# RWKV-7 chunk solve: the side work of the five doubling levels (key Gram blocks, value products, key transposes, bonus sums) moved ahead of the inverse loop on PE, DVE and ACT

A Trainium2 kernel in raw Bass, reviewed for correctness before it was run.

## The reference

~~~python
import math
import jax
import jax.numpy as jnp
from jax import lax
import numpy as np
D_MODEL = 1024
BATCH = 1
SEQ = 256
DEPTH = 4
CHUNK = 64
N_MIXERS = 3
N_LAYERS_A = (DEPTH + 2) // 3
N_LAYERS_B = (DEPTH + 1) // 3
N_LAYERS_C = DEPTH // 3
RMS_EPS = 1e-6
N_MOD = 6
D_FF = -(-8 * D_MODEL // (3 * 256)) * 256
M_D_INNER = 2 * D_MODEL
M_HEAD_DIM = 64
M_HEADS = M_D_INNER // M_HEAD_DIM
M_GROUPS = 8
M_D_STATE = 128
M_D_CONV = 4
M_CONV_DIM = M_D_INNER + 2 * M_GROUPS * M_D_STATE
M_D_IN_PROJ = M_D_INNER + M_CONV_DIM + M_HEADS
R_HEAD_DIM = 64
R_HEADS = D_MODEL // R_HEAD_DIM
R_DECAY_LORA = max(32, int(round(1.8 * D_MODEL ** 0.5 / 32)) * 32)
R_AAA_LORA = max(32, int(round(1.8 * D_MODEL ** 0.5 / 32)) * 32)
R_GATE_LORA = max(32, int(round(0.6 * D_MODEL ** 0.8 / 32)) * 32)
R_GN_EPS = 64e-5
F_HEAD_DIM = 64
F_HEADS = D_MODEL // F_HEAD_DIM
Q_BLOCK = 128
kernel_name = 'hybrid_ssd_rwkv7_fox_adaln_trunk'
def rms_norm(x, w, eps=RMS_EPS):
    xf = x.astype(jnp.float32)
    y = xf * lax.rsqrt(jnp.mean(xf * xf, axis=-1, keepdims=True) + eps)
    return (y * w.astype(jnp.float32)).astype(x.dtype)
def causal_depthwise_conv(u, w, b):
    k = w.shape[0]
    out = lax.conv_general_dilated(
        u, w[:, None, :], window_strides=(1,), padding=[(k - 1, 0)],
        dimension_numbers=('NWC', 'WIO', 'NWC'), feature_group_count=u.shape[-1])
    return out + b
def segsum(a):
    t = a.shape[-1]
    a_rep = jnp.broadcast_to(a[..., None], a.shape + (t,))
    a_rep = jnp.where(jnp.tril(jnp.ones((t, t), bool), -1), a_rep, 0.0)
    ss = jnp.cumsum(a_rep, axis=-2)
    return jnp.where(jnp.tril(jnp.ones((t, t), bool)), ss, -jnp.inf)
def ssd_chunked(x, dt, A, Bm, Cm):
    b, s, h, p = x.shape
    g, n = Bm.shape[-2:]
    j = h // g
    nc = s // CHUNK
    xd = (x.astype(jnp.float32) * dt[..., None]).reshape(b, nc, CHUNK, g, j, p)
    a = (dt * A).reshape(b, nc, CHUNK, g, j).transpose(0, 3, 4, 1, 2)
    Bc = Bm.astype(jnp.float32).reshape(b, nc, CHUNK, g, n)
    Cc = Cm.astype(jnp.float32).reshape(b, nc, CHUNK, g, n)
    a_cs = jnp.cumsum(a, axis=-1)
    Lmat = jnp.exp(segsum(a))
    scores = jnp.einsum('bclgn,bcmgn->bgclm', Cc, Bc)
    y_diag = jnp.einsum('bgclm,bgjclm,bcmgjp->bclgjp', scores, Lmat, xd)
    decay_states = jnp.exp(a_cs[..., -1:] - a_cs)
    states = jnp.einsum('bclgn,bgjcl,bclgjp->bcgjpn', Bc, decay_states, xd)
    chunk_decay = jnp.exp(a_cs[..., -1])
    def step(carry, inp):
        st, dec = inp
        return carry * dec[..., None, None] + st, carry
    init = jnp.zeros((b, g, j, p, n), jnp.float32)
    _, prev = lax.scan(step, init, (jnp.moveaxis(states, 1, 0), jnp.moveaxis(chunk_decay, -1, 0)))
    prev = jnp.moveaxis(prev, 0, 1)
    y_off = jnp.einsum('bclgn,bcgjpn,bgjcl->bclgjp', Cc, prev, jnp.exp(a_cs))
    return (y_diag + y_off).reshape(b, s, h, p).astype(x.dtype)
def mamba2_mixer(h, in_w, conv_w, conv_b, dt_bias, A_log, d_skip, norm_w, out_w):
    b, s, _ = h.shape
    zxbcdt = h @ in_w
    z, xbc, dt = jnp.split(zxbcdt, [M_D_INNER, M_D_INNER + M_CONV_DIM], axis=-1)
    xbc = jax.nn.silu(causal_depthwise_conv(xbc, conv_w, conv_b))
    xs, Bm, Cm = jnp.split(xbc, [M_D_INNER, M_D_INNER + M_GROUPS * M_D_STATE], axis=-1)
    xs = xs.reshape(b, s, M_HEADS, M_HEAD_DIM)
    Bm = Bm.reshape(b, s, M_GROUPS, M_D_STATE)
    Cm = Cm.reshape(b, s, M_GROUPS, M_D_STATE)
    dt = jax.nn.softplus((dt + dt_bias).astype(jnp.float32))
    A = -jnp.exp(A_log.astype(jnp.float32))
    y = ssd_chunked(xs, dt, A, Bm, Cm) + xs * d_skip[:, None]
    yg = (y.reshape(b, s, M_D_INNER) * jax.nn.silu(z)).reshape(b, s, M_GROUPS, -1)
    yg = rms_norm(yg, norm_w.reshape(M_GROUPS, -1)).reshape(b, s, M_D_INNER)
    return yg @ out_w
def rwkv7_mixer(h, mix, w_rkv, w0, w1, w2, a0, a1, a2, g1, g2, k_k, k_a, r_k, lnx_w, lnx_b, out_w):
    b, s, d = h.shape
    f32 = jnp.float32
    dx = jnp.pad(h, ((0, 0), (1, 0), (0, 0)))[:, :-1] - h
    xs = h[None] + dx[None] * mix[:, None, None, :]
    r, k, v = jnp.einsum('nbsd,nde->nbse', xs[:3], w_rkv)
    w_log = -jax.nn.softplus(-(w0 + jnp.tanh(xs[3] @ w1) @ w2)) - 0.5
    decay = jnp.exp(-jnp.exp(w_log.astype(f32)))
    a = jax.nn.sigmoid(a0 + (xs[4] @ a1) @ a2)
    g = jax.nn.sigmoid(xs[5] @ g1) @ g2
    def heads(t):
        return t.reshape(b, s, R_HEADS, R_HEAD_DIM).astype(f32)
    kk = heads(k * k_k)
    kk = kk / jnp.maximum(jnp.linalg.norm(kk, axis=-1, keepdims=True), 1e-12)
    k = k * (1 + (a - 1) * k_a)
    rh, kh, vh, ah, wh = heads(r), heads(k), heads(v), heads(a), heads(decay)
    def step(state, inp):
        r_t, w_t, k_t, v_t, kk_t, bb_t = inp
        sa = jnp.einsum('bhij,bhj->bhi', state, -kk_t)
        state = (state * w_t[:, :, None, :] + sa[..., None] * bb_t[:, :, None, :]
                 + v_t[..., None] * k_t[:, :, None, :])
        return state, jnp.einsum('bhij,bhj->bhi', state, r_t)
    tm = lambda t: jnp.moveaxis(t, 1, 0)
    s0 = jnp.zeros((b, R_HEADS, R_HEAD_DIM, R_HEAD_DIM), f32)
    _, y = lax.scan(step, s0, (tm(rh), tm(wh), tm(kh), tm(vh), tm(kk), tm(kk * ah)))
    y = jnp.moveaxis(y, 0, 1)
    mu = jnp.mean(y, axis=-1, keepdims=True)
    var = jnp.mean(jnp.square(y - mu), axis=-1, keepdims=True)
    y = ((y - mu) * lax.rsqrt(var + R_GN_EPS)).reshape(b, s, d) * lnx_w + lnx_b
    bonus = jnp.sum(rh * kh * r_k, axis=-1, keepdims=True) * vh
    y = (y + bonus.reshape(b, s, d)).astype(h.dtype)
    return (y * g) @ out_w
def fox_mixer(h, qkvf_w, fgate_b, q_norm_w, k_norm_w, out_w):
    b, s, d = h.shape
    proj = h @ qkvf_w
    q, k, v, f = jnp.split(proj, [d, 2 * d, 3 * d], axis=-1)
    q = rms_norm(q.reshape(b, s, F_HEADS, F_HEAD_DIM), q_norm_w).transpose(0, 2, 1, 3)
    k = rms_norm(k.reshape(b, s, F_HEADS, F_HEAD_DIM), k_norm_w).transpose(0, 2, 1, 3)
    v = v.reshape(b, s, F_HEADS, F_HEAD_DIM).transpose(0, 2, 1, 3)
    log_f = jax.nn.log_sigmoid((f + fgate_b).astype(jnp.float32))
    cum = jnp.cumsum(log_f, axis=1).transpose(0, 2, 1)
    scale = F_HEAD_DIM ** -0.5
    outs = []
    for qb in range(s // Q_BLOCK):
        q0 = qb * Q_BLOCK
        kend = q0 + Q_BLOCK
        logits = jnp.einsum('bhqd,bhkd->bhqk', q[:, :, q0:kend], k[:, :, :kend]).astype(jnp.float32) * scale
        logits = logits + cum[:, :, q0:kend, None] - cum[:, :, None, :kend]
        mask = (q0 + jnp.arange(Q_BLOCK))[:, None] >= jnp.arange(kend)[None, :]
        p = jax.nn.softmax(jnp.where(mask, logits, -jnp.inf), axis=-1)
        outs.append(jnp.einsum('bhqk,bhkd->bhqd', p.astype(v.dtype), v[:, :, :kend]))
    o = jnp.concatenate(outs, axis=2).transpose(0, 2, 1, 3).reshape(b, s, d)
    return o @ out_w
def swiglu_ffn(h, w1, w3, w2):
    return (jax.nn.silu(h @ w1) * (h @ w3)) @ w2
def setup_inputs(seed: int = 0) -> dict:
    key = jax.random.key(seed)
    keys = jax.random.split(key, 48)
    counter = [0]
    f32 = jnp.float32
    def nk():
        counter[0] += 1
        return keys[counter[0] - 1]
    def nrm(shape, scale):
        return jax.random.normal(nk(), shape, f32) * scale
    def unif(shape, lo, hi):
        return jax.random.uniform(nk(), shape, f32, lo, hi)
    D = D_MODEL
    na, nb, nc = N_LAYERS_A, N_LAYERS_B, N_LAYERS_C
    inv = lambda n: n ** -0.5
    x = nrm((BATCH, SEQ, D), 1.0)
    c = nrm((BATCH, D), 1.0)
    ada_w = nrm((DEPTH, D, N_MOD * D), 0.1 * inv(D))
    ada_b = nrm((DEPTH, N_MOD * D), 0.02)
    norm1_w = 1.0 + nrm((DEPTH, D), 0.02)
    norm2_w = 1.0 + nrm((DEPTH, D), 0.02)
    ffn_w1 = nrm((DEPTH, D, D_FF), inv(D))
    ffn_w3 = nrm((DEPTH, D, D_FF), inv(D))
    ffn_w2 = nrm((DEPTH, D_FF, D), inv(D_FF))
    m_in_w = nrm((na, D, M_D_IN_PROJ), inv(D))
    m_conv_w = nrm((na, M_D_CONV, M_CONV_DIM), inv(M_D_CONV))
    m_conv_b = nrm((na, M_CONV_DIM), 0.02)
    dt0 = jnp.exp(unif((na, M_HEADS), math.log(1e-3), math.log(1e-1)))
    m_dt_bias = dt0 + jnp.log(-jnp.expm1(-dt0))
    m_A_log = jnp.log(unif((na, M_HEADS), 1.0, 16.0))
    m_D = 1.0 + nrm((na, M_HEADS), 0.1)
    m_norm_w = 1.0 + nrm((na, M_D_INNER), 0.02)
    m_out_w = nrm((na, M_D_INNER, D), inv(M_D_INNER))
    r_mix = unif((nb, 6, D), 0.0, 1.0)
    r_w_rkv = nrm((nb, 3, D, D), inv(D))
    r_w0 = unif((nb, D), -6.0, 1.0)
    r_w1 = nrm((nb, D, R_DECAY_LORA), inv(D))
    r_w2 = nrm((nb, R_DECAY_LORA, D), 0.5 * inv(R_DECAY_LORA))
    r_a0 = nrm((nb, D), 0.1)
    r_a1 = nrm((nb, D, R_AAA_LORA), inv(D))
    r_a2 = nrm((nb, R_AAA_LORA, D), 0.5 * inv(R_AAA_LORA))
    r_g1 = nrm((nb, D, R_GATE_LORA), inv(D))
    r_g2 = nrm((nb, R_GATE_LORA, D), inv(R_GATE_LORA))
    r_k_k = 0.85 + nrm((nb, D), 0.02)
    r_k_a = 1.0 + nrm((nb, D), 0.02)
    r_r_k = nrm((nb, R_HEADS, R_HEAD_DIM), 0.1)
    r_lnx_w = 1.0 + nrm((nb, D), 0.02)
    r_lnx_b = nrm((nb, D), 0.02)
    r_out_w = nrm((nb, D, D), inv(D))
    f_qkvf_w = nrm((nc, D, 3 * D + F_HEADS), inv(D))
    f_fgate_b = unif((nc, F_HEADS), 1.0, 5.0)
    f_q_norm_w = 1.0 + nrm((nc, F_HEAD_DIM), 0.02)
    f_k_norm_w = 1.0 + nrm((nc, F_HEAD_DIM), 0.02)
    f_out_w = nrm((nc, D, D), inv(D))
    return {
        'x': x, 'c': c, 'ada_w': ada_w, 'ada_b': ada_b,
        'norm1_w': norm1_w, 'norm2_w': norm2_w,
        'ffn_w1': ffn_w1, 'ffn_w3': ffn_w3, 'ffn_w2': ffn_w2,
        'm_in_w': m_in_w, 'm_conv_w': m_conv_w, 'm_conv_b': m_conv_b,
        'm_dt_bias': m_dt_bias, 'm_A_log': m_A_log, 'm_D': m_D,
        'm_norm_w': m_norm_w, 'm_out_w': m_out_w,
        'r_mix': r_mix, 'r_w_rkv': r_w_rkv, 'r_w0': r_w0, 'r_w1': r_w1, 'r_w2': r_w2,
        'r_a0': r_a0, 'r_a1': r_a1, 'r_a2': r_a2, 'r_g1': r_g1, 'r_g2': r_g2,
        'r_k_k': r_k_k, 'r_k_a': r_k_a, 'r_r_k': r_r_k,
        'r_lnx_w': r_lnx_w, 'r_lnx_b': r_lnx_b, 'r_out_w': r_out_w,
        'f_qkvf_w': f_qkvf_w, 'f_fgate_b': f_fgate_b,
        'f_q_norm_w': f_q_norm_w, 'f_k_norm_w': f_k_norm_w, 'f_out_w': f_out_w,
    }
def reference(x, c, ada_w, ada_b, norm1_w, norm2_w, ffn_w1, ffn_w3, ffn_w2,
              m_in_w, m_conv_w, m_conv_b, m_dt_bias, m_A_log, m_D, m_norm_w, m_out_w,
              r_mix, r_w_rkv, r_w0, r_w1, r_w2, r_a0, r_a1, r_a2, r_g1, r_g2,
              r_k_k, r_k_a, r_r_k, r_lnx_w, r_lnx_b, r_out_w,
              f_qkvf_w, f_fgate_b, f_q_norm_w, f_k_norm_w, f_out_w):
    cond = jax.nn.silu(c)
    ia = ib = ic = 0
    for i in range(DEPTH):
        mod = (cond @ ada_w[i] + ada_b[i])[:, None, :]
        sh1, sc1, gt1, sh2, sc2, gt2 = jnp.split(mod, N_MOD, axis=-1)
        h = rms_norm(x, norm1_w[i]) * (1 + sc1) + sh1
        kind = i % N_MIXERS
        if kind == 0:
            y = mamba2_mixer(h, m_in_w[ia], m_conv_w[ia], m_conv_b[ia], m_dt_bias[ia],
                             m_A_log[ia], m_D[ia], m_norm_w[ia], m_out_w[ia])
            ia += 1
        elif kind == 1:
            y = rwkv7_mixer(h, r_mix[ib], r_w_rkv[ib], r_w0[ib], r_w1[ib], r_w2[ib],
                            r_a0[ib], r_a1[ib], r_a2[ib], r_g1[ib], r_g2[ib],
                            r_k_k[ib], r_k_a[ib], r_r_k[ib], r_lnx_w[ib], r_lnx_b[ib], r_out_w[ib])
            ib += 1
        else:
            y = fox_mixer(h, f_qkvf_w[ic], f_fgate_b[ic], f_q_norm_w[ic], f_k_norm_w[ic], f_out_w[ic])
            ic += 1
        x = x + (1 + gt1) * y
        h = rms_norm(x, norm2_w[i]) * (1 + sc2) + sh2
        x = x + (1 + gt2) * swiglu_ffn(h, ffn_w1[i], ffn_w3[i], ffn_w2[i])
    return x
_drawn_inputs = setup_inputs
def setup_inputs(seed=0):
    import zlib
    import numpy as np
    out = dict(_drawn_inputs(seed))
    spreads = {}
    factors = {'r_w1': 4.009,
     'r_w2': 4.121,
     'r_a0': 2.889,
     'r_k_k': 8.0,
     'r_k_a': 4.964,
     'r_lnx_w': 6.085,
     'r_lnx_b': 5.798,
     'f_q_norm_w': 8.0,
     'f_k_norm_w': 8.0}
    for name, (base, spread) in spreads.items():
        noise = np.random.default_rng([zlib.crc32(name.encode()), seed]).standard_normal(out[name].shape)
        drawn = base * np.exp(spread * noise) if base else spread * noise
        out[name] = jnp.asarray(drawn.astype(out[name].dtype))
    for name, factor in factors.items():
        out[name] = (out[name] * factor).astype(out[name].dtype)
    return out
~~~

## The kernel before

This version passed the check below.

Parts that the change does not touch are left out, as marked.

~~~python
from contextlib import ExitStack
import math
import numpy as np
import concourse.bass as bass
from concourse import mybir
ALU = mybir.AluOpType
ACT = mybir.ActivationFunctionType
AX = mybir.AxisListType
F32 = mybir.dt.float32
F32R = mybir.dt.float32r
P = 128
D = 1024
S = 256
DEPTH = 4
KD = D // P
TT = S // P
NB = 512
DFF = 2816
KF = DFF // P
M_IN = 2048
M_KT = M_IN // P
M_XBC = 4096
M_G = 8
M_H = 32
HD = 64
R_H = 16
LORA = 64
LORA_G = 160
CH = 64
NC = S // CH
EPS = 1e-6
R_GN_EPS = 64e-5
E_HALF = math.exp(-0.5)
UNIT = 1024
SLOT = 2 * UNIT
RING = 4
UNITS = 5
NADA = 24
EARLY = 4
WOVEN = 4
REFILL = (5, 9, 13, 17, 21, 26)
BEFORE_SUMS = max(EARLY + 1, WOVEN + 2)
MIXER_REDUCED = {8: 2, 10: 3, 13: 4}
NEG = -1e30
VECTORS = [("c", KD), ("norm1_w", 4 * KD), ("norm2_w", 4 * KD), ("m_conv_w", 256), ("m_conv_b", 64),
           ("m_norm_w", 32), ("r_mix", 48), ("r_w0", 8), ("r_a0", 8), ("r_k_k", 8), ("r_k_a", 8),
           ("r_r_k", 8), ("r_lnx_w", 8), ("r_lnx_b", 8), ("ada_b", 192)]
COL = {}
# ... lines 49 to 52 left out
NVEC = _at
NVT = -(-NVEC // P)
N_ROWS = 1
VEC_LAYOUT = {"c": "a d -> (a d)", "ada_b": "a d -> (a d)", "norm1_w": "a d -> (a d)", "norm2_w": "a d -> (a d)", "m_conv_w": "a b d -> (a b d)",
# ... lines 57 to 69 left out
def trunk(nc, t, out):
    with ExitStack() as ctx:
        def sb(name, shape):
            return ctx.enter_context(nc.sbuf_tensor(name, shape, F32))
        def sem(name):
            return ctx.enter_context(nc.semaphore(name))
        base = -(-nc.sbuf_base // 32) * 32
        ARENA = 25600
# ... lines 78 to 96 left out
        ident_r = ctx.enter_context(nc.sbuf_tensor("ident_r", [P, P], F32R))
        neg_r = ctx.enter_context(nc.sbuf_tensor("neg_r", [P, P], F32R))
        sel_r = ctx.enter_context(nc.sbuf_tensor("sel_r", [P, M_H], F32R))
# ... lines 100 to 113 left out
        w_hi = ctx.enter_context(nc.sbuf_tensor("w_hi", [P, UNITS, UNIT], F32R))
        w_lo = ctx.enter_context(nc.sbuf_tensor("w_lo", [P, UNITS, UNIT], F32R))
        assert nc.sbuf_base == w_base + 4 * 2 * UNITS * UNIT
        wn_hi = ctx.enter_context(nc.sbuf_tensor("wn_hi", [P, KD, M_H], F32R))
        wn_lo = ctx.enter_context(nc.sbuf_tensor("wn_lo", [P, KD, M_H], F32R))
# ... lines 119 to 128 left out
        psum_acc = [ctx.enter_context(nc.psum_tensor(f"psum_acc{i}", [P, NB], F32)) for i in range(4)]
        psum_act = [ctx.enter_context(nc.psum_tensor(f"psum_act{i}", [P, NB], F32)) for i in range(2)]
        psum_dve = [ctx.enter_context(nc.psum_tensor(f"psum_dve{i}", [P, NB], F32)) for i in range(2)]
        def carve(off, *dims):
# ... lines 133 to 135 left out
            if len(dims) == 2:
                v = v.rearrange("p (a b) -> p a b", a=dims[0])
            elif len(dims) == 3:
                v = v.rearrange("p (a b c) -> p a b c", a=dims[0], b=dims[1])
            elif len(dims) == 4:
                v = v.rearrange("p (a b c d) -> p a b c d", a=dims[0], b=dims[1], c=dims[2])
            return v
# ... lines 143 to 174 left out
        NE = 2 * R_H
# ... lines 176 to 188 left out
        r_bt = arena[:, 0:2048].rearrange("p (t d) -> p t d", t=TT)
        r_kt = arena[:, 4096:6144].rearrange("p (t d) -> p t d", t=TT)
        r_xsR, r_xsV = carve(19456, KD, S), carve(21504, KD, S)
        r_hgS = sb("r_hgS", [P, 2, S])
# ... lines 193 to 267 left out
        for l in range(DEPTH):
            if l % 3 == 0:
# ... lines 270 to 276 left out
                for i in range(8):
                    load_down(split, ("mout", o), t["m_out_w"][o], i)
                    if l == 0 and 3 <= i < 7:
                        load_ada(0, 13 + i)
            elif l % 3 == 1:
                for i in range(2):
                    load_cols(add, ("rkv", 1, i), t["r_w_rkv"][0, 1], i * 256)
# ... lines 284 to 327 left out
        def _(pe):
# ... lines 329 to 594 left out
            def mamba(o):
# ... lines 596 to 605 left out
                def weave(steps):
                    for at in range(place["step"], place["step"] + steps):
# ... lines 608 to 612 left out
                        if k == KD - 1 and u == 0:
                            unit_read(last)
                        elif k == KD - 1:
                            last.then_inc(woven_full, 1)
                            unit_release.append((woven_full, WOVEN * o + g + 1))
# ... lines 618 to 775 left out
            def rwkv():
# ... lines 777 to 853 left out
                def half(i):
                    return slice(64 * i, 64 * i + 64)
                def tokens(c):
                    return slice(c * CH, (c + 1) * CH)
                def gram(who, pair, lh, rh):
                    b, last = open_two(who), [None, None]
                    for e in range(8):
                        k, tt = 4 * pair + e // 2, e % 2
                        for q in range(2):
                            for par in range(2):
                                c = tokens(2 * tt + par)
                                last[q] = mm(b[q][half(par), e * CH:(e + 1) * CH], lh[half(q), k, c], rh[half(q), k, c])
                    return close_two(who, *last)
                def each(who, pair, lh, rh):
                    b, last = open_two(who), [None, None]
                    for turn in range(2):
                        for e in range(8):
                            for s in range(2):
                                pr = half(turn ^ s)
                                E = 8 * (2 * pair + s) + e
                                last[s] = mm(b[s][pr, e * CH:(e + 1) * CH], lh[pr, E, :], rh(pr, E))
                    return close_two(who, *last)
                def both(pair, lh):
                    n = jobs["aux"]
                    pe.wait_ge(aux_free, n)
                    for e in range(8):
                        k, tt = 4 * pair + e // 2, e % 2
                        for q in range(2):
                            b = psum_acc[(n + 2 * (e // 4) + q) % 4]
                            for par in range(2):
                                c = tokens(2 * tt + par)
                                o = b[half(par), e % 4 * P:(e % 4 + 1) * P].rearrange("p (a d) -> p a d", a=2)
                                last = mm(o, lh[half(q), k, c], r_key_query[half(q), :, k * S + c.start:k * S + c.stop])
                            if e % 4 == 3:
                                close_aux(last)
                def value(pr, E):
                    h = 2 * (4 * (E // 16) + E % 8 // 2) + E // 8 % 2
                    return r_vt[pr, E % 2, h * HD:(h + 1) * HD]
                pe.wait_ge(acc_free, 4 * count["down"])
                grown, N_read, P_read, X_read = {}, {}, {}, {}
                def product(lv, pair):
                    if lv == 1:
                        read_out("act", N_read[pair])
                        pe.wait_ge(inverse_ready, 2 * pair + 2)
                    else:
                        pe.wait_ge(aux_free, grown[pair])
                    b, last = open_two("dve"), [None, None]
                    for i in range(8):
                        for odd in range(2):
                            E = 16 * pair + 2 * i + odd
                            for h in range(2):
                                last[h] = mm(b[h][half(odd), i * CH:(i + 1) * CH], r_N[half(h), E, :], r_Z[half(h), E, :])
                    P_read[pair] = close_two("dve", *last)
                    for s in range(2):
                        b = open_bank("act")
                        for m in range(4):
                            E = 8 * (2 * pair + s) + 2 * m
                            last = tr(b[:, m * P:(m + 1) * P], r_Z[:, E:E + 2, :].rearrange("p e d -> p (e d)"))
                        X_read[pair] = close_bank("act", last)
                def grow(lv, pair):
                    read_out("dve", P_read[pair])
                    read_out("act", X_read[pair])
                    b, last = open_two("aux"), [None, None]
                    for i in range(8):
                        for h in range(2):
                            for odd in range(2):
                                last[odd] = mm(b[odd][half(h), i * CH:(i + 1) * CH], r_X[half(odd), 16 * pair + 2 * i + h, :],
                                               r_P[half(odd), 16 * pair + 8 * h + i, :])
                    grown[pair] = close_two("aux", *last)
                def beside(lv):
                    if lv < 3:
                        both(lv - 1, Ki)
                    elif lv == 3:
                        each("act", 0, r_before, value)
                        each("act", 1, r_before, value)
                    else:
                        turned(r_k if lv == 4 else r_s)
                        bonus(2 * lv - 8)
                        bonus(2 * lv - 7)
                pe.wait_ge(r_v2p, 2)
                both(0, Bi)
                N_read[0] = gram("act", 0, KKd, Bi)
                turned(r_v)
                both(1, Bi)
                N_read[1] = gram("act", 1, KKd, Bi)
                turned(r_xsA)
                for lv in range(1, 6):
                    product(lv, 0)
                    product(lv, 1)
                    beside(lv)
                    grow(lv, 0)
                    grow(lv, 1)
                note("chunks")
                for pair in range(2):
                    pe.wait_ge(aux_free, grown[pair])
                    for hf, who in enumerate(("act", "dve")):
                        b, last = open_two(who), [None, None]
                        for turn in range(2):
                            for e in range(4):
                                for s in range(2):
                                    pr = half(turn ^ s)
                                    E = 8 * (2 * pair + s) + 4 * hf + e
                                    last[s] = mm(b[s][pr, e * P:(e + 1) * P], r_Z[pr, E, :], r_KU[pr, E, :, :].rearrange("p a d -> p (a d)"))
                        close_two(who, *last)
                mark["solved"] = jobs["dve"]
                all_read_out()
                def chunk_round(banks, chunks, *terms):
                    last = [None, None]
                    for k in range(KD):
                        for n, (lh, rh) in enumerate(terms):
                            for s, c in enumerate(chunks):
                                tt, pr = c // 2, half(c % 2)
                                for q in range(2):
                                    h = 2 * k + q
                                    last[s] = mm(banks[s][half(q), k * HD:(k + 1) * HD], lh(pr, h, tt), rh(pr, h, tt),
                                                 n == 0, n == len(terms) - 1)
                    return last
                def by_head(v):
                    return lambda pr, h, tt: v[pr, tt, h * HD:(h + 1) * HD]
                def by_entry(v):
                    return lambda pr, h, tt: v[pr, 16 * (h // 8) + 8 * (h % 2) + 2 * (h % 8 // 2) + tt, :]
                G, H = by_entry(r_GH[:, :, 0, :]), by_entry(r_GH[:, :, 1, :])
                states = (by_head(r_bt), H), (by_head(r_kt), by_head(r_vt))
                first = jobs["aux"] + 1
                close_two("aux", *chunk_round(open_two("aux"), (0, 1), *states))
                turned = close_two("dve", *chunk_round(open_two("dve"), (2, 1), (G, by_head(r_bt))))
                close_aux(chunk_round((open_aux(),), (2,), *states)[0])
                close_two("dve", *chunk_round(open_two("dve"), (2, 1), (G, by_entry(r_Arb))))
                def carry(c):
                    b = open_aux()
                    for q in range(2):
                        for k in range(KD):
                            last = mm(b[half(q), k * HD:(k + 1) * HD], r_T[c][half(q), k, :], r_St[c][half(q), k, :])
                    return close_aux(last)
                inner = (H, by_entry(r_Arb)), (by_head(r_vt), by_entry(r_upto))
                pe.wait_ge(aux_free, first)
                read_out("dve", turned)
                second = carry(1)
                close_two("act", *chunk_round(open_two("act"), (0, 1), *inner))
                pe.wait_ge(aux_free, second)
                third = carry(2)
                close_two("act", *chunk_round(open_two("act"), (2, 3), *inner))
                b = open_bank("dve")
                close_bank("dve", chunk_round((b,), (3,), (G, by_entry(r_Arb)))[0])
                shifted = jobs["dve"]
                def outer(banks, chunks):
                    last = [None, None]
                    for turn in range(2):
                        for k in range(KD):
                            for s, c in enumerate(chunks):
                                qr = half(turn ^ s)
                                last[s] = mm(banks[s][qr, k * HD:(k + 1) * HD], r_St[c][qr, k, :], Rd[qr, k, tokens(c)])
                    return last
                read_out("dve", shifted - 1)
                close_two("dve", *outer(open_two("dve"), (1, 2)))
                pe.wait_ge(aux_free, third)
                read_out("dve", shifted)
                b = open_bank("dve")
                close_bank("dve", outer((b,), (3,))[0])
                pe.wait_ge(aux_free, jobs["aux"])
                note("gn")
                all_read_out()
                for j in range(4):
                    b = open_bank("dve")
# ... lines 1018 to 1059 left out
            for l in range(DEPTH):
                if l % 3 == 0:
                    mamba(l // 3)
                elif l % 3 == 1:
                    rwkv()
                else:
# ... lines 1066 to 1068 left out
        def _(dve):
            V = nc.vector
# ... lines 1071 to 1121 left out
            def stream(until):
                if not rwkv_done[0]:
                    until = min(until, before_rwkv)
                while at["load"] < len(loads):
                    n = at["load"]
                    if n in unit_of:
# ... lines 1128 to 1139 left out
                        release[n] = (split_ready, unit_of[n] + 2)
                    elif keys[n][0] == "ada":
                        if u_next(n) >= until:
                            return
# ... lines 1144 to 1379 left out
            def rwkv():
# ... lines 1381 to 1400 left out
                    tell(mixed(1, r_xsB, k), xk_ready)
                inputs(3, r_xsA)
                inputs(4, r_xsR)
                inputs(5, r_xsV)
                key_out(0)
                key_out(1)
                dve.wait_ge(act_full, m0 + 2)
                inputs(0, r_xsR)
                dve.wait_ge(act_full, m0 + 3)
                inputs(2, r_xsV)
                key_scaled(0)
                key_scaled(1)
                dve.wait_ge(act_free, m0 + 11)
                for k in range(KD):
                    tell(V.tensor_tensor_scan(r_dx[:, k, :], rs, r_s[:, k, :], 0.0, ALU.mult, ALU.add))
                tell(V.tensor_tensor(r_s[:, :, :], r_dx[:, :, :], r_s[:, :, :], ALU.subtract), r_v2a)
                for j in (2, 3):
                    key_out(j)
                    key_scaled(j)
                dve.wait_ge(r_a2v, 5)
                tell(V.tensor_scalar(flat(r_xsB), flat(r_xsB), 1e-12, None, ALU.max))
                tell(V.reciprocal(flat(r_xsB), flat(r_xsB)))
                tell(V.tensor_tensor(flat(r_xsA), flat(r_xsA), flat(r_xsB), ALU.mult))
                tell(V.scalar_tensor_tensor(out=r_xsB[:, :, :], in0=r_a[:, :, :], scalar=-1.0, in1=wide("r_k_a", 0), op0=ALU.add, op1=ALU.mult))
                tell(V.scalar_tensor_tensor(out=flat(r_k), in0=flat(r_xsB), scalar=1.0, in1=flat(r_k), op0=ALU.add, op1=ALU.mult), r_v2a)
                tell(V.scalar_tensor_tensor(out=flat(r_s), in0=flat(r_xsA), scalar=-1.0, in1=flat(r_s), op0=ALU.mult, op1=ALU.mult))
                tell(V.tensor_tensor(flat(r_xsA), flat(r_xsA), flat(r_a), ALU.mult))
                dve.wait_ge(r_a2v, 6)
                tell(V.tensor_tensor(flat(r_xsA), flat(r_xsA), flat(r_xsB), ALU.mult))
                tell(V.tensor_tensor(flat(r_a), flat(r_r), flat(r_k), ALU.mult))
                tell(V.tensor_tensor(r_a[:, :, :], r_a[:, :, :], wide("r_r_k", 0), ALU.mult), r_v2p)
                tell(V.tensor_tensor(flat(r_k), flat(r_k), flat(r_xsB), ALU.mult))
                dve.wait_ge(r_a2v, 7)
                tell(V.tensor_copy(pend[:, :, :], r_dx[:, :, CH - 1:S:CH]))
                tell(V.tensor_tensor(flat(r_r), flat(r_r), flat(r_dx), ALU.mult), r_v2p)
                def bonus(j):
                    b = take_aux()
                    v = flat(r_v[:, 2 * j:2 * j + 2, :])
                    give_aux(V.tensor_tensor(v, v, b[:, :], ALU.mult))
                def unit(v, u):
                    return v[:, 8 * u:8 * u + 8, :]
                def blocks(b, n=8):
                    return b[:, :].rearrange("p (e d) -> p e d", e=n)
                def every(m, n=8):
                    return m.unsqueeze(1).broadcast_to([P, n, CH])
                def both(pair, near, near_mask, far):
                    for i in range(2):
                        for q in range(2):
                            b = take_aux()[:, :].rearrange("p (e a d) -> p e a d", e=4, a=2)
                            E = slice(8 * (2 * pair + q) + 4 * i, 8 * (2 * pair + q) + 4 * i + 4)
                            tell(V.tensor_tensor(near[:, E, :], b[:, :, 0, :], every(near_mask, 4), ALU.mult))
                            give_aux(V.tensor_tensor(far[:, E, :], b[:, :, 1, :], every(upto_c[:, :], 4), ALU.mult))
                def first_inverses(pair):
                    both(pair, r_Z, level[:, 0, :], r_Arb)
                    for u in (2 * pair, 2 * pair + 1):
                        tell(V.tensor_tensor(unit(r_Z, u), unit(r_Z, u), every(eye_c[:, :]), ALU.add), inverse_ready)
                def product(lv, pair):
                    for h in range(2):
                        b = take()
                        give(V.tensor_tensor(unit(r_P, 2 * pair + h), blocks(b), every(level[:, lv, :]), ALU.mult))
                def grow(pair):
                    for odd in range(2):
                        b = take_aux()
                        v = r_Z[:, 16 * pair + odd:16 * pair + 16:2, :]
                        give_aux(V.tensor_tensor(v, v, blocks(b), ALU.add))
                def beside(lv):
                    if lv < 3:
                        both(lv - 1, r_before, before_c[:, :], r_upto)
                    elif lv > 3:
                        bonus(2 * lv - 8)
                        bonus(2 * lv - 7)
                first_inverses(0)
                first_inverses(1)
                for lv in range(1, 6):
                    product(lv, 0)
                    product(lv, 1)
                    beside(lv)
                    grow(0)
                    grow(1)
                def ending(c):
                    return pend[:, :, c:c + 1].broadcast_to([P, KD, HD])
                for pair in range(2):
                    for u in (2 * pair, 2 * pair + 1):
                        b = take()
                        give(V.tensor_copy(r_GH[:, 8 * u + 4:8 * u + 8, :, :], b[:, :].rearrange("p (e a d) -> p e a d", e=4, a=2)))
                for c, dst in ((0, r_St[1]), (1, r_F1)):
                    b = take_aux()
                    give_aux(V.tensor_tensor(dst[:, :, :], blocks(b), ending(c), ALU.mult))
                for c in (2, 1):
                    b = take()
                    give(V.tensor_tensor(r_T[c][:, :, :], blocks(b), every(eye_c[:, :]), ALU.add))
                b = take_aux()
                give_aux(V.tensor_tensor(r_F2[:, :, :], blocks(b), ending(2), ALU.mult))
                def shifted(c):
                    b = take()
                    cs = slice(c * CH, (c + 1) * CH)
                    give(V.tensor_tensor(r_r[:, :, cs], r_r[:, :, cs], blocks(b), ALU.add))
                shifted(2)
                shifted(1)
                rwkv_done[0] = True
                for c, rest in ((1, r_F1), (2, r_F2)):
                    stream(rout0 + c)
                    b = take_aux()
                    tell(V.tensor_tensor(r_St[c + 1][:, :, :], blocks(b), ending(c), ALU.mult))
                    give_aux(V.tensor_tensor(r_St[c + 1][:, :, :], r_St[c + 1][:, :, :], rest[:, :, :], ALU.add))
                shifted(3)
                stream(rout0 + 3)
                for c in range(1, NC):
                    b = take()
                    cs = slice(c * CH, (c + 1) * CH)
                    dve.wait_ge(act_free, mark["chunks"][0] + 4 + c + 1)
                    give(V.tensor_tensor(r_k[:, :, cs], r_k[:, :, cs], blocks(b), ALU.add))
                for j in range(4):
                    b = take()
                    v = flat(r_k[:, 2 * j:2 * j + 2, :])
                    give(V.scalar_tensor_tensor(out=v, in0=b[:, :], scalar=-1.0 / HD, in1=v, op0=ALU.mult, op1=ALU.add))
                    if j < 2:
                        stream(rout0 + 4 + j)
                def low(j):
                    v = slice(2 * j, 2 * j + 2)
                    dve.wait_ge(ry_hi_ready, j + 1)
                    tell(V.tensor_tensor(flat(ry_lo[:, v, :]), flat(r_k[:, v, :]), flat(ry_hi[:, v, :]).bitcast(F32), ALU.subtract), ry_split, hold=False)
                for j in range(4):
                    dve.wait_ge(r_a2v, 8 + j)
                    v = flat(r_k[:, 2 * j:2 * j + 2, :])
                    tell(V.tensor_tensor(v, v, flat(r_dx[:, 2 * j:2 * j + 2, :]), ALU.mult))
                    for u in range(2):
                        k = 2 * j + u
                        tell(V.tensor_scalar(r_k[:, k, :], r_k[:, k, :], col("r_lnx_w", k), col("r_lnx_b", k), ALU.mult, ALU.add))
                    tell(V.tensor_tensor(v, v, flat(r_v[:, 2 * j:2 * j + 2, :]), ALU.add))
                    b = take()
                    give(V.tensor_tensor(v, v, b[:, :], ALU.mult))
                    if j:
                        low(j - 1)
                low(3)
                stream(rout0 + KD + UNITS - 3)
            dve.wait_ge(masks_ready, 1)
            for rounded, exact in ((ident_r, ident[:, :]), (neg_r, neg[:, 0:P]), (sel_r, sel[:, :])):
                tell(V.tensor_copy(rounded[:, :], exact), selectors_ready)
            dve.wait_ge(cond_ready, 1)
            for i in range(8):
                next_part()
                if i == 3:
                    split_narrow(1, M_H)
                if i == 6:
                    dve.wait_ge(vcol_ready, 1)
                    reduced_part(0, 0, False)
            stream(1)
            reduced_part(0, 1, False)
            stream(2)
            for l in range(DEPTH):
# ... lines 1552 to 1554 left out
                if l % 3 == 0:
                    mamba(l // 3)
                elif l % 3 == 1:
                    rwkv()
                else:
# ... lines 1560 to 1568 left out
        def _(act):
            A = nc.scalar.activation
# ... lines 1571 to 1798 left out
                            if p >= 4:
                                act.wait_ge(dve_full, d0 + p - 3)
                            give(A(fpT[:, h % 4, :], b[:, 0:384], ACT.Copy))
                stream(first_unit("fout", 0) + KD + UNITS - 2)
            def rwkv():
                b = take()
                give(A(r_hid[0:64, 0, :], b[0:64, 0:S], ACT.Tanh))
                b = take()
                give(A(r_hid[64:128, 0, :], b[64:128, 0:S], ACT.Copy))
                b = take()
                tell(A(r_hgS[:, 0, :], b[:, 0:S], ACT.Sigmoid))
                give(A(r_hgS[0:32, 1, :], b[0:32, S:2 * S], ACT.Sigmoid))
                for j in range(4):
                    for dst, w in ((r_s, "r_w0"), (r_a, "r_a0")):
                        b = take()
                        for u in range(2):
                            k = 2 * j + u
                            ins = A(dst[:, k, :], b[:, u * S:(u + 1) * S], ACT.Sigmoid, bias=col(w, k))
                            give(ins) if u else tell(ins)
                def features(dst, j):
                    b = take()
                    give(A(flat(dst[:, 2 * j:2 * j + 2, :]), b[:, :], ACT.Copy))
                def tokens(dst):
                    for j in range(4):
                        b = take()
                        give(A(dst[:, :, 256 * j:256 * j + 256], b[:, :].rearrange("p (t d) -> p t d", t=TT), ACT.Copy))
                log_exp_table()
                act.wait_ge(r_v2a, 1)
                tell(A(flat(r_s), flat(r_s), ACT.Exp, scale=-E_HALF), r_a2v)
                for j in range(4):
                    act.wait_ge(k_scaled, j + 1)
                    if j == 0:
                        act.wait_ge(dve_free, mark["kproj"][1] + 4)
                    tell(A(flat(r_xsB[:, 2 * j:2 * j + 2, :]), flat(r_xsA[:, 2 * j:2 * j + 2, :]), ACT.Square), r_a2p)
                features(r_r, 0)
                features(r_r, 1)
                for j in range(4):
                    b = take()
                    give(A(flat(r_xsB[:, 2 * j:2 * j + 2, :]), b[:, :], ACT.Sqrt))
                    tell(A(small[:, 6:7], epsc[:, 2:3], ACT.Copy), r_a2v)
                log_exp_table()
                features(r_r, 2)
                features(r_r, 3)
                act.wait_ge(r_v2a, 2)
                tell(A(flat(r_xsB), flat(r_dx), ACT.Exp, scale=E_HALF), r_a2v)
                tell(A(flat(r_dx), flat(r_dx), ACT.Exp, scale=-E_HALF), r_a2v)
                for j in range(4):
                    features(r_v, j)
                def blocks(b):
                    return b[:, :].rearrange("p (e d) -> p e d", e=8)
                def powers(pair):
                    for u in (2 * pair, 2 * pair + 1):
                        b = take()
                        give(A(r_N[:, 8 * u:8 * u + 8, :], blocks(b), ACT.Copy))
                def inverse_turned():
                    for u in range(4):
                        b = take()
                        give(A(r_X[:, 8 * u:8 * u + 8, :], blocks(b), ACT.Copy))
                def before_values(pair):
                    for u in (2 * pair, 2 * pair + 1):
                        b = take()
                        give(A(r_KU[:, 8 * u:8 * u + 8, 1, :], blocks(b), ACT.Copy))
                def key_tokens():
                    for j in range(4):
                        b = take()
                        for q in range(2):
                            E = 16 * (j // 2) + 8 * q + 4 * (j % 2)
                            ins = A(r_KU[:, E:E + 4, 0, :].rearrange("p (k t) d -> p t k d", t=TT),
                                    b[:, :].rearrange("p (t k q d) -> p q t k d", t=TT, k=2, q=2)[:, q], ACT.Copy)
                            give(ins) if q else tell(ins)
                powers(0)
                tokens(r_vt)
                powers(1)
                tokens(r_bt)
                for lv in range(1, 6):
                    inverse_turned()
                    if lv == 3:
                        before_values(0)
                        before_values(1)
                    elif lv == 4:
                        tokens(r_kt)
                    elif lv == 5:
                        key_tokens()
                for u in range(4):
                    b = take()
                    give(A(r_GH[:, 8 * u:8 * u + 4, :, :], b[:, :].rearrange("p (e a d) -> p e a d", e=4, a=2), ACT.Copy))
                act.wait_ge(dve_full, mark["solved"])
                rwkv_done[0] = True
                stream(rout0 + 2)
                for c in range(NC):
                    b = take()
                    give(A(r_k[:, :, c * CH:(c + 1) * CH], blocks(b), ACT.Copy))
                    if c % 2:
                        stream(rout0 + 3 + c // 2)
                stream(rout0 + UNITS)
                for j in range(4):
                    act.wait_ge(dve_free, mark["gn"][1] + j + 1)
                    tell(A(flat(r_dx[:, 2 * j:2 * j + 2, :]), flat(r_k[:, 2 * j:2 * j + 2, :]), ACT.Square), r_a2p)
                for j in range(4):
                    b = take()
                    v = flat(r_dx[:, 2 * j:2 * j + 2, :])
                    give(A(v, b[:, :], ACT.Ln, scale=1.0 / HD, bias=epsc[:, 1:2]))
                    tell(A(v, v, ACT.Exp, scale=-0.5), r_a2v)
                for j in range(4):
                    act.wait_ge(dve_free, mark["gate"] + j + 1)
                    v = slice(2 * j, 2 * j + 2)
                    tell(A(flat(ry_hi[:, v, :]), flat(r_k[:, v, :]), ACT.Copy), ry_hi_ready)
                stream(rout0 + KD + UNITS - 2)
            b = take()
            tell(A(vcol[:, 0:KD], b[:, 0:KD], ACT.Silu), cond_ready)
            give(A(small[:, 7:8], vcol[:, 0:1], ACT.Copy))
            for name, r, m, p0, tile in vector_parts()[1:]:
                src = t[name].rearrange(VEC_LAYOUT[name]).rearrange("(r p) -> r p", p=P)
                act.dma_start(vrow[p0:p0 + m, tile, :], src[r:r + m, :]).then_inc(vec_landed, 16)
            log_exp_table()
            for dst, src in (
                    (rowb[:, 64:128], t["m_A_log"].rearrange("a h -> (a h)").partition_broadcast(P)),):
                act.dma_start(dst, src).then_inc(row_landed, 16)
            act.dma_start(rowb[:, 144:208], t["m_D"].rearrange("a h -> (a h)").partition_broadcast(P)).then_inc(d_landed, 16)
            for dst, src in (
                    (qkw[0:64, 0:1], t["f_q_norm_w"].rearrange("a h -> h a")), (qkw[64:128, 0:1], t["f_q_norm_w"].rearrange("a h -> h a")),
                    (qkw[0:64, 1:2], t["f_k_norm_w"].rearrange("a h -> h a")), (qkw[64:128, 1:2], t["f_k_norm_w"].rearrange("a h -> h a"))):
                with nc.allow_non_contiguous_dma(reason="a few columns"):
                    act.dma_start(dst, src).then_inc(qkw_landed, 16)
            for dst, src in (
                    (nbias[0:M_H, 0:2], t["m_dt_bias"].rearrange("a h -> h a")),
                    (nbias[0:R_H, 2:3], t["f_fgate_b"].rearrange("a h -> h a"))):
                with nc.allow_non_contiguous_dma(reason="a few columns"):
                    act.dma_start(dst, src).then_inc(nbias_landed, 16)
            for v in range(NVT):
                b = take()
                r = min(P, NVEC - v * P)
                r0 = 0 if v else KD
                give(A(vcol[:, v * P + r0:v * P + r], b[:, r0:r], ACT.Copy))
            tell(A(small[:, 7:8], vcol[:, 0:1], ACT.Copy), vcol_ready)
            for j in range(4):
                b = take()
                give(A(flat(x[:, 2 * j:2 * j + 2, :]), b[:, :], ACT.Copy))
            act.wait_ge(consts, 1)
            for l in range(DEPTH):
                norm(l, 0)
                if l % 3 == 0:
                    mamba(l // 3)
                elif l % 3 == 1:
                    rwkv()
                else:
                    fox()
                norm(l, 1)
                ffn(l)
            for j in (0, 2):
                b = take()
                give(A(x_rows[:, :, 2 * j * P:(2 * j + 2) * P], b[:, :].rearrange("p (t d) -> p t d", t=TT), ACT.Copy))
                tell(A(small[:, 0:1], epsc[:, 2:3], ACT.Copy), rows_act)
        @block.gpsimd
        def _(pool):
            G = nc.gpsimd
            n = [0]
# ... lines 1956 to 2028 left out
_OUTS = [((1, S, D), 'float32')]
def kernel(**inputs):
# ... lines 2031 to 2036 left out
    for name in inputs:
        a = _np.ascontiguousarray(inputs[name])
        arrays[f"in_{name}_dram"] = a
        args[name] = nc.dram_tensor(f"in_{name}_dram", a.shape, _mybir.dt.from_np(a.dtype), kind="ExternalInput").ap()
    outs = []
    for i, (shape, dtype) in enumerate(_OUTS):
        dt = _mybir.dt.from_np(_np.dtype(dtype))
        outs.append(nc.dram_tensor(f"out_{i}_dram", shape, dt, kind="ExternalOutput").ap())
# ... lines 2045 to 2048 left out
~~~

## The change

The RWKV layer builds its per-chunk triangular inverse in five product/grow levels and used to slot one piece of independent work, `beside(lv)`, into each level. This version runs all five `beside` steps first, in their old order, and then runs the levels back to back. PE, DVE and ACT are reordered alike so that each PSUM bank family still sees jobs in one agreed order. The inverse loop is then a plain product/grow chain, with `r_before`, `r_upto`, `r_KU`, `r_kt` and the bonus already prepared.

~~~diff
--- before.py
+++ after.py
@@ -937,11 +937,12 @@
                 both(1, Bi)
                 N_read[1] = gram("act", 1, KKd, Bi)
                 turned(r_xsA)
                 for lv in range(1, 6):
+                    beside(lv)
+                for lv in range(1, 6):
                     product(lv, 0)
                     product(lv, 1)
-                    beside(lv)
                     grow(lv, 0)
                     grow(lv, 1)
                 note("chunks")
                 for pair in range(2):
@@ -1471,11 +1472,12 @@
                         bonus(2 * lv - 7)
                 first_inverses(0)
                 first_inverses(1)
                 for lv in range(1, 6):
+                    beside(lv)
+                for lv in range(1, 6):
                     product(lv, 0)
                     product(lv, 1)
-                    beside(lv)
                     grow(0)
                     grow(1)
                 def ending(c):
                     return pend[:, :, c:c + 1].broadcast_to([P, KD, HD])
@@ -1869,17 +1871,14 @@
                 powers(0)
                 tokens(r_vt)
                 powers(1)
                 tokens(r_bt)
+                before_values(0)
+                before_values(1)
+                tokens(r_kt)
+                key_tokens()
                 for lv in range(1, 6):
                     inverse_turned()
-                    if lv == 3:
-                        before_values(0)
-                        before_values(1)
-                    elif lv == 4:
-                        tokens(r_kt)
-                    elif lv == 5:
-                        key_tokens()
                 for u in range(4):
                     b = take()
                     give(A(r_GH[:, 8 * u:8 * u + 4, :, :], b[:, :].rearrange("p (e a d) -> p e a d", e=4, a=2), ACT.Copy))
                 act.wait_ge(dve_full, mark["solved"])
~~~

## The check

The check is the build for the chip, then a run in the instruction-level simulator with its race detector on. The run must end, and the outputs must be finite and agree with the reference within bounds. The ways it can end:

A. it passes
B. a data race: two accesses to the same memory (SBUF, PSUM or DRAM) that nothing orders, a PSUM bank conflict among them
C. a semaphore race: a wait that different increments can meet, or an increment or clear that is not ordered with a wait and can change what the wait sees
D. deadlock or hang: instructions wait on each other for ever, whether the build finds the cycle, the simulator stops, or the run times out
E. NaN or inf turns up in an output or on the way
F. wrong values: finite, but they differ from the reference by more than the check allows
G. a read of memory that was never written or still holds another tile's data, or an access out of bounds
H. the build refuses the kernel: no space, an operand or instruction that the hardware rules do not allow, or a check of the builder such as low-precision accumulation
I. the chip stops the program with an error

## The review, before the run

The risk in such a move is a dependency that was carried by a wait inside the loop. The job order of each PSUM family comes first, then each buffer.

**aux banks (`psum_acc`, PE to DVE).** PE now issues `both(0,Bi)`, `both(1,Bi)`, `both(0,Ki)`, `both(1,Ki)`, four bonuses, then the grows. DVE takes `first_inverses(0)`, `first_inverses(1)`, `both(0, r_before…)`, `both(1, …)`, four bonuses, then the grows. The orders agree. Bank order inside `both` also agrees: half outer, `q` inner.

**act banks (PE to ACT).** PE's order is gram 2, `turned(r_v)` 4, gram 2, `turned(r_xsA)` 4, `each` 2+2, `turned(r_k)` 4, `turned(r_s)` 4, then 4 per level. ACT's order is `powers`, `tokens(r_vt)`, `powers`, `tokens(r_bt)`, `before_values` twice, `tokens(r_kt)`, `key_tokens`, then `inverse_turned`. These agree. Totals at `note("chunks")` and `mark["solved"]` are unchanged.

**dve banks and deadlock.** Only the products use the dve banks here, in unchanged order. `read_out("act", N_read[pair])` and the `inverse_ready` waits at level 1 refer to earlier work. No engine waits on something that now lies behind it.

**Inputs of the moved work.** `pe.wait_ge(r_v2p, 2)` precedes everything and follows DVE's last writes to the key and query operands. DVE's in-place bonus on `r_v` follows PE's bonus job, which follows `turned(r_v)`. `r_vt`, read through `value`, is complete if `open_two("act")` frees both act banks, because that means every earlier ACT read-out is done.

**r_N, r_P, r_X, r_Z.** Their chain of `P_read`, `X_read` and `grown` waits is untouched.

**r_before (DVE writes, PE reads).** DVE writes it in `both`: `tell(V.tensor_tensor(near[:, E, :], …))`, followed by `give_aux` on the far half. PE reads it in `each("act", pair, r_before, value)`.

In the old loop `each` stood at level 3, after `product(3, ·)`. That product executed `pe.wait_ge(aux_free, grown[pair])` with `grown` from level 2. Those grow jobs come after `both(1, Ki)` in aux order, so the wait covered every write of `r_before`. `each` itself never mentions `aux_free`; `open_two("act")` concerns the act banks.

With n0 as the aux count at `both(0, Bi)`, the new order gives:
- `both(0, Ki)` is jobs n0+9 to n0+12 and fills `r_before` entries 0–15.
- `both(1, Ki)` first waits for `aux_free >= n0+12`. `each("act", 0, …)`, which reads entries 0–15, is therefore ordered.
- `both(1, Ki)` is jobs n0+13 to n0+16, and DVE fills entries 16–31 from them.
- `each("act", 1, …)` reads entries 16–31 (`E = 8 * (2 * pair + s) + e`). It needs `aux_free >= n0+16`, but PE executes no aux wait after the n0+12 one.

The next aux wait on PE is in the first bonus, after `turned(r_k)`. No path through ACT helps. `each` 1 waits only for ACT's read-out of earlier act jobs, and ACT's sequence from `powers(0)` to `before_values` shows only PSUM takes, with no wait on DVE.

DVE's eight masked multiplies for pair 1 can still be running, or not begun, when PE loads these entries as the stationary operand. PE and DVE are independent instruction streams, so nothing but a semaphore orders them. Issue distance, the 32 matmuls of `each` 0, is not an ordering.

If the read wins, stale arena content enters `r_KU[..., 1, :]` for heads 8–15. A race detector should report the pair before any output comparison.

**Arena aliases.** `r_kt` and `r_KU` are now written earlier, and not all carve offsets are visible. What the old code kept live across the levels cannot overlap them. Buffers that died before level 3 are released by PE program order behind its `r_v2p` wait, so this looks safe.

**Numerics and build.** The operations, shapes and dtypes are the same.

The least trusted place is `each("act", 1, r_before, value)` directly behind `both(1, Ki)`.

A 7%, B 82%, C 1%, D 2%, E 2%, F 3%, G 2%, H 1%, I 0%.

Forecast: B

## The result

The version failed with a data race.

~~~text
RaceCondition: Single-core race (core 0)
READ(r_before_64) without proper synchronization with prior op WRITE(r_before_64) which is DVE instruction #740, but this READ is only synchronized with DVE instructions through #739.
Prior Instruction I-16569 : DVE TensorTensor wait:S[aux_bank_full]>=13 out=[dt.float32@r_before_64_set+1024:[[2048, 128], [1, 256]]] in=[dt.float32@psum_acc0_set:[[512, 128], [128, 4], [1, 64]], dt.float32@before_c_set:[[64, 128], [0, 4], [1, 64]]] op=AluOpType.mult  update:S[dve_step]++1
Current Instruction I-4665 :  PE Matmult wait:S[act_bank_free]>=124 out=[dt.float32@psum_act0_set:[[512, 64], [1, 64]]] in=[dt.float32@hT_set+512:[[2048, 64], [1, 64]], dt.float32@r_before_64_set+1024:[[2048, 64], [1, 64]]] start_tensor_calc=True stop_tensor_calc=True tile_size=(64, 64) tile_position=(0, 0) 
~~~

## The repair

A later version passed the same check. Against the failing version:

~~~diff
--- before.py
+++ after.py
@@ -918,18 +918,19 @@
                         for h in range(2):
                             for odd in range(2):
                                 last[odd] = mm(b[odd][half(h), i * CH:(i + 1) * CH], r_X[half(odd), 16 * pair + 2 * i + h, :],
                                                r_P[half(odd), 16 * pair + 8 * h + i, :])
                     grown[pair] = close_two("aux", *last)
                 def beside(lv):
                     if lv < 3:
                         both(lv - 1, Ki)
                     elif lv == 3:
+                        pe.wait_ge(aux_free, jobs["aux"])
                         each("act", 0, r_before, value)
                         each("act", 1, r_before, value)
                     else:
                         turned(r_k if lv == 4 else r_s)
                         bonus(2 * lv - 8)
                         bonus(2 * lv - 7)
                 pe.wait_ge(r_v2p, 2)
                 both(0, Bi)
                 N_read[0] = gram("act", 0, KKd, Bi)
~~~

## Why

**The fault.** `each("act", 1, r_before, value)` reads blocks that DVE writes for jobs PE has only just issued, and PE waits for nothing that covers those writes. Moving `beside(lv)` out of the level loop removed the wait that used to cover them.

**Counting the aux jobs.** Each call of PE's `both` closes four aux jobs: two values of `e` with `e % 4 == 3`, times two of `q`. Let n0 be the aux count before `both(0, Bi)`.

- `both(0, Bi)` and `both(1, Bi)` are jobs n0+1 to n0+8.
- `both(0, Ki)` is jobs n0+9 to n0+12.
- `both(1, Ki)` is jobs n0+13 to n0+16.

The message shows the DVE write with `wait:S[aux_bank_full]>=13` on `psum_acc0`. With n0 = 0 this is the first job of `both(1, Ki)`, whose bank is `psum_acc[12 % 4]`. DVE's matching slice for pair 1, i = 0, q = 0 is entries 16 to 19. That is offset 16 × 64 = 1024 with 256 elements, exactly as printed.

**The read.** In `each`, pair 1 starts at turn 0, e = 0, s = 0. There E = 16 and `pr` is partitions 0–63, so the operand offset is again 1024. `value` gives h = 8, which is column 512, matching `hT_set+512`. The output is the start of `psum_act0`.

**The order PE had.** The last aux wait before this read is `pe.wait_ge(aux_free, n)` in `both(1, Ki)`, with n = 12. Job 12 is released by DVE's `give_aux` on the far half. The next DVE instruction is the near-half multiply of job 13. This fits "only synchronized with DVE instructions through #739" and a racing write of #740.

The read itself carries only `wait:S[act_bank_free]>=124`. That wait concerns banks ACT has emptied and does not cover these DVE writes. The reads of `each("act", 0, …)` use entries 0–15 from jobs 9 to 12, so the wait for 12 covers them.

**Why the earlier version passed.** There `each` came at level 3, after `product(3, ·)`. That product ran `pe.wait_ge(aux_free, grown[pair])`, with `grown` set at level 2. Those grow jobs follow `both(1, Ki)` in aux order, so the wait covered every write of `r_before`.

**The repair.** Its one added line is `pe.wait_ge(aux_free, jobs["aux"])`, placed before the two `each` calls. At that point `jobs["aux"]` is 16, so PE waits for the releases of jobs 13 to 16. DVE issues each near-half write before the `give_aux` of the same job, so all of pair 1's `r_before` writes precede the read. This adds a real producer-to-consumer order and is a cure; the repaired version passed the check.

It creates no cycle. PE has already issued the matmuls of jobs 13 to 16, and DVE's code for them waits on nothing that PE issues after the new line.

Only pair 1 needed the wait. Placing it between the two `each` calls should also suffice; that is not run.

**What the evidence does not settle.** The bodies of `tell`, `give_aux` and `open_two` are left out. That #739 is the far-half multiply of job 12 is read from code order. No run shows what values a read ahead of the write would have returned.

## On a chip

It could do harm on a chip: PE could take old or half-written `r_before` entries, giving wrong values in `r_KU[..., 1, :]` for heads 8–15 with nothing to stop the run. This rests on the code and on the Trainium skill's page "Trainium Architecture — The Big Picture", which says engines run independently and unsynchronised access to the same memory is a real hazard. No chip run is shown, so how often the read would win is open.

## The review in hindsight

The review was right in letter, buffer and instruction pair. The deciding step was to ask which wait had ordered `r_before` in the old loop, finding it inside `product(3, ·)`, and then to count the new order: "It needs `aux_free >= n0+16`, but PE executes no aux wait after the n0+12 one." The message's 13, offset 1024 and #739 against #740 agree with that count. It also correctly cleared pair 0.

One small flaw: it said a read that wins the race would pick up "stale arena content". The code shown does not place `r_before` in the arena, and the message names the tensor `r_before_64`. What the bytes held before the write was not established. The conclusion does not depend on it.

## What to carry to other kernels

When independent work is hoisted out of a loop, list for each buffer it reads the wait that ordered the writer before, and check whether that wait lived in a neighbouring step that has now moved behind it. A consumer's wait for its own output bank orders it after the engine that empties that bank; check separately what orders it after the engine that wrote its operand. Count the release semaphore for each half of a split buffer: here a wait for 12 covered the first half, and the second half needed 16.
